# A change to a kernel

A Trainium2 kernel in raw Bass for eight cores. Each change is traced through the code before it is run; then its result is given, and at the end why.

## The inputs

From the reference program:

~~~python
D_MODEL = 2048
BATCH = 4
SEQ = 2048
DEPTH = 1
DEC_BATCH = 128
DEC_SEQ = 4
PAST_LEN = 16384
MIX_WIDTH = D_MODEL
C_CONV = MIX_WIDTH // 2
C_POOL = MIX_WIDTH - C_CONV
CONV_HEADS = 8
CONV_HEAD_DIM = C_CONV // CONV_HEADS
CONV_WIDTH = 31
POOL_WINDOWS = (2, 4, 8, 16)
N_POOL_GROUPS = len(POOL_WINDOWS)
POOL_GROUP = C_POOL // N_POOL_GROUPS
MAX_WINDOW = max(POOL_WINDOWS)
D_FF = 4 * D_MODEL
N_META = 16
EPS = 1e-6
def setup_inputs(seed: int = 0) -> dict:
    key = jax.random.key(seed)
    ks = jax.random.split(key, 20)
    f32 = jnp.float32
    n = lambda k, s, sc: jax.random.normal(k, s, f32) * sc
    return {
        "x_prompt": n(ks[0], (BATCH, SEQ, D_MODEL), 1.0),
        "x_sample": n(ks[1], (DEC_BATCH, DEC_SEQ, D_MODEL), 1.0),
        "state_conv": n(ks[2], (DEPTH, DEC_BATCH, CONV_WIDTH - 1, C_CONV), 0.5),
        "state_pool": n(ks[3], (DEPTH, DEC_BATCH, MAX_WINDOW - 1, C_POOL), 1.0),
        "meta_tokens": n(ks[4], (N_META, D_MODEL), 1.0),
        "norm_mix_g": 1.0 + n(ks[5], (DEPTH, D_MODEL), 0.02),
        "w_in": n(ks[6], (DEPTH, D_MODEL, 2 * C_CONV + C_POOL), D_MODEL ** -0.5),
        "w_dw": n(ks[7], (DEPTH, CONV_WIDTH, C_CONV), CONV_WIDTH ** -0.5),
        "b_dw": n(ks[8], (DEPTH, C_CONV), 0.02),
        "conv_ln_g": 1.0 + n(ks[9], (DEPTH, C_CONV), 0.02),
        "conv_ln_b": n(ks[10], (DEPTH, C_CONV), 0.02),
        "w_pool": n(ks[11], (DEPTH, N_POOL_GROUPS, POOL_GROUP, POOL_GROUP), POOL_GROUP ** -0.5),
        "pool_scale": 1.0 + n(ks[12], (DEPTH, C_POOL), 0.1),
        "w_out": n(ks[13], (DEPTH, C_CONV + C_POOL, D_MODEL), (C_CONV + C_POOL) ** -0.5),
        "norm_ffn_g": 1.0 + n(ks[14], (DEPTH, D_MODEL), 0.02),
        "w_up": n(ks[15], (DEPTH, D_MODEL, D_FF), D_MODEL ** -0.5),
        "w_down": n(ks[16], (DEPTH, D_FF, D_MODEL), D_FF ** -0.5),
        "final_norm_g": 1.0 + n(ks[17], (D_MODEL,), 0.02),
    }
~~~

## The kernel

This version passes the check below. Parts that the changes do not touch are left out, as marked.

~~~python
import contextlib
import numpy as np
import concourse.bass as bass
import concourse.mybir as mybir
from concourse.bass_utils import run_bass_kernel_spmd
F32 = mybir.dt.float32
BF16 = mybir.dt.bfloat16
AF = mybir.ActivationFunctionType
ALU = mybir.AluOpType
D = 2048
NPR = 1024
NH = 30
NS = 64
NSEQ = 16
PC = NH + NPR
NCOL = PC + NS
NTOK = NPR + NS
# ... lines 18 to 21 left out
UW = 1608
RW = 1600
XW = PC + NSEQ * 19
NR = 9
ARENA_BYTES = 212800
def bc(ap, dims):
    return bass.AP(ap.tensor, ap.offset, [list(ap.ap[0])] + [list(d) for d in dims])
TB = [(0, 512), (512, 512), (1024, 94)]
TBK = [(0, 512), (512, 512), (1024, 64)]
# ... lines 31 to 45 stand in the diff
    xs0_d = dr("xs0", [8, 128, 1024])
# ... lines 47 to 53 stand in the diff
    wpool_d = dr("w_pool", [128, 4 * 2 * 256])
    gv_d = dr("gv", [128, 48])
    prm_d = dr("prm", [128, 32])
    tap_d = dr("tap", [128, 8 * 4 * 8])
# ... lines 58 to 67 left out
    with contextlib.ExitStack() as st:
        arena = st.enter_context(nc.sbuf_tensor("arena", [128, ARENA_BYTES // 4], F32))
        psum = st.enter_context(nc.psum_tensor("psum", [128, 8, 512], F32))
        sem = lambda n: st.enter_context(nc.semaphore(n))
        def view(off, dtype, nelem):
            nb = nelem * (4 if dtype == F32 else 2)
            assert off % 4 == 0 and nb % 4 == 0 and off + nb <= ARENA_BYTES, (off, nb)
            v = arena[:, off // 4:(off + nb) // 4]
            return v if dtype == F32 else v.bitcast(dtype)
# ... lines 77 to 86 left out
        o_ring = alloc(NR * 4096)
        o_ht = alloc(16 * NCOL * 2)
        o_hc = alloc(16 * NTOK * 2)
        o_p = alloc(32768 + 3 * UW * 2)
        o_z = alloc(8 * NTOK * 4 + 3 * 2048 + NTOK * 4)
# ... lines 92 to 99 left out
        onesf = view(o_onesf, F32, 128)
        onesb = view(o_onesb, BF16, 128)
        GV = view(o_gv, F32, 48).rearrange("p (k c) -> p k c", k=3)
        PRM = view(o_prm, F32, 32).rearrange("p (j k) -> p j k", j=8)
        TAP = view(o_tap, F32, 256).rearrange("p (j k) -> p j k", j=8)
        I32 = view(o_i32, F32, 32)
        EPSC = view(o_eps, F32, 1)
        WP = view(o_wp, BF16, 2048).rearrange("p (g k d) -> p g k d", g=4, k=2)
        RSB = view(o_rs, F32, NCOL)
# ... lines 109 to 114 stand in the diff
        HT = view(o_ht, BF16, 16 * NCOL).rearrange("p (c t) -> p c t", c=16)
        H2T = view(o_ht, BF16, 16 * NTOK).rearrange("p (c t) -> p c t", c=16)
        HC = view(o_hc, BF16, 16 * NTOK).rearrange("p (c t) -> p c t", c=16)
        AT = view(o_hc, BF16, 16 * NTOK).rearrange("p (c t) -> p c t", c=16)
# ... lines 119 to 127 stand in the diff
        U = [view(o_u + s * UW * 2, BF16, UW) for s in range(3)]
        R = [view(o_z + q * RW * 2, BF16, RW) for q in range(4)]
        C32 = [view(o_c32 + s * NTOK * 4, F32, NTOK) for s in range(2)]
        V = view(o_v, F32, NTOK)
        CB = view(o_cb, BF16, NTOK)
        CSQ = view(o_cb + NTOK * 2, BF16, NTOK)
        WT = [view(o_wt + s * 2048, BF16, 1024).rearrange("p (q k m) -> p q k m", q=4, k=8) for s in range(2)]
        SIG = [view(o_sig + s * NCOL * 4, F32, NCOL) for s in range(2)]
        X1 = [view(o_p + d * NTOK * 4, F32, NTOK) for d in range(8)] + [view(o_z + d * NTOK * 4, F32, NTOK) for d in range(8)]
        X1Q = [view(o_p, F32, 4 * NTOK), view(o_p + 16 * NTOK, F32, 4 * NTOK), view(o_z, F32, 4 * NTOK), view(o_z + 16 * NTOK, F32, 4 * NTOK)]
        RR = [view(o_z + 8 * NTOK * 4 + s * 2048, F32, 512) for s in range(3)]
        SQL = [view(o_z + 8 * NTOK * 4 + s * 2304, F32, 576) for s in range(2)]
        ACC = view(o_z + 8 * NTOK * 4 + 3 * 2048, F32, NTOK)
# ... lines 141 to 164 stand in the diff
                    unit((kind, j, tb), "dve")
                if kind == "cv":
                    unit((kind, j, tb), "act")
                if kind == "ln":
# ... lines 169 to 174 left out
        for d, tb in WO_ORDER:
# ... lines 176 to 194 left out
        unit(("ss", 2, 0), "act")
        for q in range(4):
            unit(("dc", q), "dve")
# ... lines 198 to 220 stand in the diff
        s_gv, s_par, s_wp = sem("gv_in"), sem("par_in"), sem("wp_in")
        s_hist = [sem("hist_in%d" % i) for i in range(3)]
        s_xh = [sem("xhist_in%d" % i) for i in range(2)]
        s_xr = [sem("xr_in%d" % i) for i in range(7)]
        s_r = sem("r_in")
        s_const = sem("const_ready")
        s_sq, s_acc = sem("square"), sem("sum_step")
# ... lines 228 to 233 stand in the diff
        s_h2, s_at = sem("h2_ready"), sem("at_done")
        s_y, s_out, s_copy = sem("y_ready"), sem("y_out"), sem("hist_out")
        s_yg = sem("y_times_g")
        def sync_program():
            eng = nc.sync
# ... lines 239 to 246 stand in the diff
            eng.dma_start(out=TAP, in_=tap_d.rearrange("p (j k) -> p j k", j=8)).then_inc(s_par, 16)
# ... lines 248 to 254 stand in the diff
                eng.dma_start(out=XB[k % 2][:, PC:XW], in_=xph_d[7 - k]).then_inc(s_xh[k % 2], 16)
            def load_r(j):
                eng.wait_ge(s_read["dve"], max(RANK[("a", j, tb)] for tb in range(3)))
                eng.wait_ge(s_u, j + 1)
                if j >= 1:
                    eng.wait_ge(s_unit, done(("cv", j - 1, 2)))
                for q in range(4):
                    eng.dma_start(out=R[q], in_=bc(U[j % 3][32 * q:32 * q + 32, :], [[2, 4], [1, RW]])).then_inc(s_r, 16)
# ... lines 263 to 285 left out
            for k, (c0, n) in enumerate((CA, CB0)):
                for d in range(0, 16, 2):
                    eng.wait_ge(s_y, 16 * k + d + 2)
                    src = X1Q[d // 4].rearrange("p (d t) -> p d t", d=4)[:, d % 4:d % 4 + 2, c0:c0 + n]
# ... lines 290 to 292 left out
            for q in range(4):
                eng.wait_ge(s_y, 33 + q)
                src = X1Q[q].rearrange("p (d t) -> p d t", d=4)[:, :, c0:c0 + n]
                eng.dma_start(out=y_d[:, 4 * q:4 * q + 4, c0:c0 + n], in_=src).then_inc(s_out, 16)
                n_out += 1
            eng.wait_ge(s_out, 16 * n_out)
            eng.wait_ge(s_copy, 32)
        def gpsimd_program():
# ... lines 301 to 308 stand in the diff
                    g, i = divmod(b - BLK_UP, 32)
                    src = wup_d[16 * g + i] if i < 16 else wdn_d[16 * g + i - 16]
                if b >= NR:
                    eng.wait_ge(s_unit, LAST[b - NR])
                eng.dma_start(out=RING[b % NR], in_=src).then_inc(s_w[b % NR], 16)
            def load_hist(j):
                if j >= 3:
                    eng.wait_ge(s_r, 64 * (j - 2))
                eng.dma_start(out=U[j % 3][:, PC:PC + NSEQ * 34], in_=uch_d[j]).then_inc(s_hist[j % 3], 16)
            def sig_times_rs(j, tb):
                c0, n = TB[tb]
# ... lines 320 to 352 stand in the diff
                        sig_times_rs(j, tb)
                if kind in "gax":
                    load_w(NR + n)
# ... lines 356 to 360 left out
            eng.wait_ge(s_unit, done(("up", NG - 1, GF - 1, 2)))
            for i in range(NLATE):
                eng.dma_start(out=WL[i], in_=wdn_d[64 - NLATE + i]).then_inc(s_wl[i], 16)
# ... lines 364 to 376 stand in the diff
                b = begin(name)
                for c in range(16):
                    ins = eng.matmul(bank(b, n), W16[slot][:, c, :], HT[:, c, c0:c0 + n], start=(c == 0), stop=(c == 15))
                ins.then_inc(s_unit, 1)
            def sum_squares(k, tb, src, steps):
                c0, n = (TBK if k else TB)[tb]
# ... lines 383 to 419 stand in the diff
                for tb, (c0, n) in enumerate(TBK):
                    b = begin(("cv", j, tb))
                    for k in range(8):
                        o = c0 + 8 * (k // 2) + k % 2
                        for q in range(4):
                            dst = psum[32 * q:32 * q + 32, b, 0:n]
                            if tb < 2:
                                rhs = R[q][:, o:o + n]
                            else:
                                dst = dst.rearrange("p (s t) -> p s t", s=NSEQ)
                                rhs = bc(R[q][:, PC - 1024 + o:], [[34, NSEQ], [1, 4]])
                            ins = eng.matmul(dst, WT[j % 2][:, q, k, :], rhs, start=(k == 0), stop=(k == 7))
# ... lines 432 to 439 left out
            def pool_mm(gi):
                eng.wait_ge(s_wp, 16)
                eng.wait_ge(s_pool, 8 - 2 * gi)
                for tb, (c0, n) in enumerate(TBK):
                    for oc in range(2):
                        b = begin(("pm", gi, oc, tb))
                        for kc in range(2):
                            src = PD[(7 - 2 * gi - kc) % 4]
                            if tb < 2:
                                out, rhs = bank(b, n), src[:, NH + c0:NH + c0 + n]
                            else:
                                out = bank(b, n).rearrange("p (s t) -> p s t", s=NSEQ)
                                rhs = bc(src[:, PC + 15:], [[19, NSEQ], [1, 4]])
                            ins = eng.matmul(out, WP[:, gi, kc, oc * 128:(oc + 1) * 128], rhs, start=(kc == 0), stop=(kc == 1))
# ... lines 454 to 467 stand in the diff
                    n += 1
                    for tb in range(3):
                        proj((kind, j, tb), slot, tb)
# ... lines 471 to 491 left out
            for g in range(NG):
                for f in range(GF):
                    slot = weights(BLK_UP + 32 * g + f)
                    for tb, (c0, n) in enumerate(TBK):
# ... lines 496 to 499 left out
                        for c in range(16):
                            ins = eng.matmul(bank(b, n), W16[slot][:, c, :], H2T[:, c, c0:c0 + n], start=(c == 0), stop=(c == 15))
# ... lines 502 to 542 left out
            for q in range(4):
                c0, n = CC0
                b = begin(("dc", q))
                for i in range(4):
                    wd = last_block(4 * q + i)
                    ins = last_down(bank(b)[:, n * i:n * i + n], wd, c0, n)
                    if q == 0 and i == 2:
                        last_squares(0, CB0[0], CB0[1], ACC_B)
                ins.then_inc(s_unit, 1)
            b = begin(("ss", 2, 3))
            eng.wait_ge(s_acc, ACC_C)
            for i in range(4):
# ... lines 555 to 561 stand in the diff
            if d > 0:
                na += 1
            ACC_STEP[(1, d, tb)] = na
        SQ_LAST, ACC_LAST = {}, {}
        for k, rows in (("a", 16), ("b", 16), ("c", 4)):
            for i in range(rows):
# ... lines 568 to 571 left out
                ACC_LAST[(k, i)] = na
        ACC_A, ACC_B, ACC_C = ACC_LAST[("a", 15)], ACC_LAST[("b", 15)], ACC_LAST[("c", 3)]
        def scalar_program():
# ... lines 575 to 581 stand in the diff
                b = got(("ss", k, tb))
# ... lines 583 to 603 stand in the diff
                eng.activation(out=SIG[j % 2][:, c0:c0 + n], in_=SIG[j % 2][:, c0:c0 + n], func=AF.Sigmoid).then_inc(s_sig, 1)
            tables = lambda name: eng.preload_act_table_set(name)
            LOGEXP, SIGM = "natural_log_exp_and_others", "sigmoid_and_others"
# ... lines 607 to 628 stand in the diff
                if j >= 2:
                    eng.wait_ge(s_ct, j - 1)
                if j >= 1:
                    eng.wait_ge(s_unit, done(("e2", j - 1, 2)))
                for tb, (c0, n) in enumerate(TBK):
                    b = got(("cv", j, tb))
                    eng.activation(out=CB[:, c0:c0 + n], in_=bank(b, n), func=AF.Identity, bias=bias).then_inc(s_cb, 1)
# ... lines 636 to 654 left out
            for kind, j in MAIN:
# ... lines 656 to 668 left out
                if kind == "pm":
                    for tb, (c0, n) in enumerate(TBK):
                        for oc in range(2):
                            b = got(("pm", j, oc, tb))
                            jo = 2 * j + oc
                            eng.activation(out=HC[:, 8 + jo, c0:c0 + n], in_=bank(b, n), func=AF.Identity, scale=PRM[:, jo, 3:4]
                                           ).then_inc(s_read["act"], 1)
            tables(LOGEXP)
            def square(k, d, tb):
                c0, n = TBK[tb]
                i = SQ_STEP[(k, d, tb)]
                if d == 0:
# ... lines 681 to 687 stand in the diff
            for d, tb in WO_ORDER:
                c0, n = TBK[tb]
                eng.wait_ge(s_read["dve"], RANK[("wo", d, tb)])
# ... lines 691 to 729 left out
            for q in range(4):
                eng.wait_ge(s_read["dve"], RANK[("dc", q)])
                src = X1Q[q].rearrange("p (d t) -> p d t", d=4)[:, :, c0:c0 + n]
                dst = SQL[q % 2][:, 0:512] if q else ACC4
# ... lines 734 to 736 left out
                if q < 3:
                    eng.wait_ge(s_sq, SQ_LAST[("c", q)])
                    times_g(q)
            last_rsqrt(3, c0, n)
            eng.wait_ge(s_sq, SQ_LAST[("c", 3)])
            times_g(3)
        def vector_program():
# ... lines 744 to 750 stand in the diff
                if acc_n[0]:
# ... lines 752 to 789 stand in the diff
                    eng.tensor_tensor(out=U[j % 3][:, c0:c0 + n], in0=bank(b, n), in1=SIG[j % 2][:, c0:c0 + n], op=ALU.mult
                                      ).then_inc(s_read["dve"], 1)
                else:
                    eng.tensor_tensor(out=UFP[:, j, :], in0=bank(b, 94), in1=SIG[j % 2][:, 1024:NCOL], op=ALU.mult
                                      ).then_inc(s_read["dve"], 1)
                    eng.wait_ge(s_read["dve"], RANK[("a", j, 2)])
                    eng.tensor_copy(U[j % 3][:, 1024:PC], UFP[:, j, 0:30])
                    eng.wait_ge(s_hist[j % 3], 16 * (j // 3 + 1))
                    eng.tensor_copy(bc(U[j % 3][:, PC + 30:], [[34, NSEQ], [1, 4]]),
                                    UFP[:, j, 30:94].rearrange("p (s t) -> p s t", s=NSEQ)).then_inc(s_u, 1)
            def pool_in(j, tb):
                c0, n = TB[tb]
                k = 7 - j
                b = got(("x", j, tb))
                if k >= 2:
                    eng.wait_ge(s_pool, k - 1)
                if tb < 2:
                    eng.tensor_tensor(out=XB[k % 2][:, c0:c0 + n], in0=bank(b, n), in1=RSB[:, c0:c0 + n], op=ALU.mult
                                      ).then_inc(s_read["dve"], 1)
                else:
                    eng.tensor_tensor(out=XFP[:, j, :], in0=bank(b, 94), in1=RSB[:, 1024:NCOL], op=ALU.mult
                                      ).then_inc(s_read["dve"], 1)
                    eng.wait_ge(s_read["dve"], RANK[("x", j, 2)])
                    eng.tensor_copy(XB[k % 2][:, 1024:PC], XFP[:, j, 0:30])
                    eng.wait_ge(s_xh[k % 2], 16 * (k // 2 + 1))
                    eng.tensor_copy(bc(XB[k % 2][:, PC + 15:], [[19, NSEQ], [1, 4]]),
                                    XFP[:, j, 30:94].rearrange("p (s t) -> p s t", s=NSEQ)).then_inc(s_xb, 1)
            pstep = [0]
            def pooling(j):
                k = 7 - j
                w = WINDOWS[j // 2]
                X, src = XB[k % 2], XB[k % 2]
                eng.wait_ge(s_xb, k + 1)
                if k >= 1:
                    eng.wait_ge(s_pool, k)
                for i in range(1, j // 2 + 2):
                    sh, lo = 2 ** (i - 1), 2 ** i - 1
                    dst = SAB[(i - 1) % 2]
                    if i > 1:
                        eng.wait_ge(s_pstep, pstep[0])
                    eng.tensor_tensor(out=dst[:, lo:XW], in0=src[:, lo:XW], in1=src[:, lo - sh:XW - sh], op=ALU.add
                                      ).then_inc(s_pstep, 1)
                    pstep[0] += 1
                    src = dst
                eng.wait_ge(s_pstep, pstep[0])
                if k >= 4:
                    eng.wait_ge(s_unit, done(("pm", (11 - k) // 2, 1, 2)))
                eng.scalar_tensor_tensor(out=PD[k % 4][:, NH:XW], in0=src[:, NH:XW], scalar=1.0 / w, in1=X[:, NH:XW],
                                         op0=ALU.mult, op1=ALU.subtract).then_inc(s_pool, 1)
            def taps(j):
                if j >= 2:
                    eng.wait_ge(s_unit, done(("cv", j - 2, 2)))
                eng.tensor_tensor(out=WT[j % 2].rearrange("p q k m -> p (q k) m"), in0=bc(I32, [[0, 32], [1, 32]]),
                                  in1=bc(TAP[:, j, :], [[1, 32], [0, 32]]), op=ALU.mult).then_inc(s_wt, 1)
# ... lines 844 to 850 stand in the diff
                                      ).then_inc(s_read["dve"], 1)
                    eng.tensor_tensor(out=V[:, c0:c0 + n], in0=bank(be, n), in1=V[:, c0:c0 + n], op=ALU.subtract
                                      ).then_inc(s_read["dve"], 1)
            def normalise(j):
                eng.wait_ge(s_rstd, j + 1)
                eng.wait_ge(s_read["dve"], RANK[("e2", j, 2)])
                eng.scalar_tensor_tensor(out=C32[j % 2], in0=C32[j % 2], scalar=PRM[:, j, 1:2], in1=V, op0=ALU.mult, op1=ALU.mult
                                         ).then_inc(s_z, 1)
            def silu(j):
                eng.wait_ge(s_sg, j + 1)
# ... lines 861 to 884 stand in the diff
                    step = {"g": gate, "a": glu, "x": pool_in}[kind]
                    step(j, 0)
                    if due is not None:
# ... lines 888 to 987 left out
def kernel(x_prompt, x_sample, state_conv, state_pool, meta_tokens, norm_mix_g, w_in, w_dw, b_dw,
# ... lines 989 to 995 left out
    tap = np.zeros((32, CC), np.float32)
    tap[0:31] = f(w_dw)[0]
    tap = f(tap.reshape(4, 4, 2, 8, 4, 32).transpose(5, 1, 3, 4, 0, 2).reshape(128, 256))
# ... lines 999 to 1005 stand in the diff
    wpl = f(f(w_pool)[0].reshape(4, 2, 128, 256).transpose(2, 0, 1, 3).reshape(128, 2048))
    in_maps = []
    for i in range(8):
# ... lines 1009 to 1014 left out
        xt = f(xin.T).reshape(16, 128, NCOL)
        part = lambda a, k: f(a.reshape(16 // k, k, 128, a.shape[2]).transpose(0, 2, 1, 3).reshape(16 // k, 128, k * a.shape[2]))
        sc = f(state_conv[0, 16 * i:16 * i + 16])
        sp = f(state_pool[0, 16 * i:16 * i + 16])
        uch = np.zeros((8, 128, NSEQ, 34), np.float32)
        uch[:, :, :, 0:30] = sc.transpose(2, 0, 1).reshape(8, 128, NSEQ, 30)
        xph = np.zeros((8, 128, NSEQ, 19), np.float32)
# ... lines 1022 to 1028 stand in the diff
    if "nc" not in _NC_CACHE:
        _NC_CACHE["nc"] = build()
    res = run_bass_kernel_spmd(_NC_CACHE["nc"], in_maps, core_ids=list(range(8)))
    outs = res.results
# ... lines 1033 to 1054 left out
~~~

## The check

Each version is built for the chip and then run in the instruction-level simulator with its race detector on. The run must end, and the outputs must be finite and agree with the reference within bounds. A version can fail by a data race, a semaphore race, a deadlock, NaN or inf, wrong values, a read of memory that it has not written, or a refusal by the build. The simulator fills memory that was never written with NaN and refuses most reads of bytes that still belong to an earlier tile.

## Change 1, to the kernel above

~~~diff
--- before.py
+++ after.py
@@ -31,15 +31,16 @@
 NG, GF = 4, 16
 CA, CB0, CC0 = (512, 576), (0, 384), (384, 128)
 NLATE = 7
-FIRST = [("g", 0), ("a", 0), ("g", 1), ("a", 1), ("g", 2)]
-MAIN = [("x", 7), ("x", 6), ("cv", 0), ("g", 3), ("ln", 0), ("a", 3), ("cv", 1), ("x", 5), ("ln", 1), ("g", 4),
-        ("cv", 2), ("a", 4), ("ln", 2), ("pm", 3), ("x", 4), ("cv", 3), ("g", 5), ("ln", 3), ("a", 5), ("cv", 4), ("pm", 2), ("g", 6),
+FIRST = [("g", 0), ("g", 1), ("a", 0), ("a", 1)]
+MAIN = [("x", 6), ("g", 2), ("cv", 0), ("a", 2), ("ln", 0), ("g", 3), ("cv", 1), ("a", 3), ("ln", 1), ("x", 5), ("cv", 2),
+        ("g", 4), ("ln", 2), ("pm", 3), ("a", 4), ("x", 4), ("cv", 3), ("g", 5), ("ln", 3), ("a", 5), ("cv", 4), ("pm", 2), ("g", 6),
         ("ln", 4), ("a", 6), ("cv", 5), ("x", 3), ("ln", 5), ("g", 7), ("cv", 6), ("a", 7), ("ln", 6), ("x", 2), ("x", 1),
         ("cv", 7), ("pm", 1), ("ln", 7), ("x", 0), ("pm", 0)]
-CHUNKS = FIRST + [("a", 2)] + [it for it in MAIN if it[0] in "gax"]
-MIXED = [("a", 2, 0), ("g", 0, 2), ("a", 2, 1), ("a", 0, 2), ("g", 1, 2), ("a", 1, 2), ("g", 2, 2), ("a", 2, 2)]
+CHUNKS = FIRST + [("x", 7)] + [it for it in MAIN if it[0] in "gax"]
 ROW = {"a": 0, "g": CC, "x": 2 * CC}
-GATE_ORDER = [(j, tb) for tb in range(3) for j in range(3)] + [(j, tb) for j in range(3, 8) for tb in range(3)]
+GATE_FIRST = [(0, 0), (0, 2), (0, 1), (1, 0), (1, 2), (1, 1)]
+GATE_ORDER = GATE_FIRST + [(j, tb) for j in range(2, 8) for tb in range(3)]
+JOIN, SUM0, SUM2 = 5, 1, 7
 def build():
     nc = bass.Bass("TRN2", target_bir_lowering=False)
     dr = lambda n, s, k="ExternalInput": nc.dram_tensor(n, s, F32, kind=k).ap()
@@ -47,7 +48,8 @@
     xs1_d = dr("xs1", [8, 128, 1024])
     xs2_d = dr("xs2", [128, 16 * 94])
     xr_d = dr("xr", [4, 128, 4 * NTOK])
-    win_d = dr("w_in", [24, 128, D])
+    wq_d = dr("w_first", [4, 128, D])
+    win_d = dr("w_in", [20, 128, D])
     wout_d = dr("w_out", [16, 128, D])
     wup_d = dr("w_up", [64, 128, D])
     wdn_d = dr("w_down", [64, 128, D])
@@ -109,6 +111,7 @@
         UFP = view(o_ufp, F32, 752).rearrange("p (j t) -> p j t", j=8)
         XFP = view(o_xfp, F32, 752).rearrange("p (j t) -> p j t", j=8)
         RING = [view(o_ring + s * 4096, BF16, D) for s in range(NR)]
+        WQ = view(o_ring, BF16, 4 * D).rearrange("p (n q e) -> p n q e", n=4, q=4)
         W16 = [r.rearrange("p (c e) -> p c e", c=16) for r in RING]
         WL = [view(o_ht + i * 4096, BF16, D) for i in range(NLATE)]
         WL16 = [r.rearrange("p (c e) -> p c e", c=16) for r in WL]
@@ -119,9 +122,11 @@
         XS0 = view(o_hc, F32, 16 * 512).rearrange("p (c t) -> p c t", c=16)
         XS1 = view(o_p, F32, 16 * 512).rearrange("p (c t) -> p c t", c=16)
         XS2 = view(o_z, F32, 16 * 94).rearrange("p (c t) -> p c t", c=16)
-        SQA = [view(o_z + 6016 + s * 2048, F32, 512) for s in range(4)]
+        SQP = [view(o_z + 6016 + s * 4096, F32, 1024) for s in range(2)]
         SQ2 = view(o_z + 6016 + 8192, F32, 16 * 94)
-        ACCA = view(o_z + 6016 + 8192 + 6016, F32, NCOL)
+        ACCP = [view(o_z + 20224 + s * 4096, F32, 1024) for s in range(2)]
+        ACC2 = view(o_z + 28416, F32, 94)
+        AF2 = [view(o_hc + s * NCOL * 4, F32, NCOL) for s in range(2)]
         XB = [view(o_p + s * XW * 4, F32, XW) for s in range(2)]
         SAB = [view(o_p + (2 + s) * XW * 4, F32, XW) for s in range(2)]
         PD = [view(o_p + 4 * XW * 4 + s * XW * 2, BF16, XW) for s in range(4)]
@@ -141,24 +146,35 @@
         ACC4 = ACC[:, 512:1024]
         def bank(b, n=512):
             return psum[:, b, 0:n]
-        units, RANK = {}, {}
+        units, RANK, BANK, PREV = {}, {}, {}, {}
         reader_of, count = [], {"act": 0, "dve": 0}
-        def unit(name, engine):
-            units[name] = len(reader_of)
-            count[engine] += 1
+        last_in = [None] * 8
+        OPEN_UNITS, LATER = 15, (4, 5, 6, 0, 7, 3, 1, 2)
+        def unit(name, engine, b=None, reads=1):
+            n = len(reader_of)
+            if b is None:
+                b = LATER[(n - OPEN_UNITS) % 8]
+            units[name] = n
+            count[engine] += reads
             reader_of.append((engine, count[engine]))
             RANK[name] = count[engine]
-        for kind, j in FIRST[:2]:
-            unit((kind, j, 0), "dve")
-        unit(("ss", 0, 0), "act")
-        for kind, j in FIRST[2:]:
-            unit((kind, j, 0), "dve")
-        for kind, j in FIRST:
-            unit((kind, j, 1), "dve")
-        unit(("ss", 0, 1), "act")
-        unit(("ss", 0, 2), "act")
-        for name in MIXED:
-            unit(name, "dve")
+            BANK[name], PREV[name] = b, last_in[b]
+            last_in[b] = reader_of[-1]
+        for n, (kind, j) in enumerate(FIRST):
+            unit((kind, j, 0), "dve", n)
+        unit(("ss", 0, 0), "act", 7)
+        unit(("ss", 0, 2), "act", 2)
+        unit("four", "dve", 1, reads=4)
+        for n, (kind, j) in enumerate(FIRST):
+            units[(kind, j, 2)] = units["four"]
+            RANK[(kind, j, 2)] = RANK["four"] - 3 + n
+            BANK[(kind, j, 2)] = BANK["four"]
+        for (kind, j), b in zip(FIRST, (4, 5, 6, 0)):
+            unit((kind, j, 1), "dve", b)
+        unit(("ss", 0, 1), "act", 7)
+        for tb, b in enumerate((3, 1, 2)):
+            unit(("x", 7, tb), "dve", b)
+        assert len(reader_of) == OPEN_UNITS
         for kind, j in MAIN:
             for tb in range(3):
                 if kind in "gax":
@@ -198,23 +214,32 @@
         unit(("ss", 2, 3), "act")
         def done(name):
             return units[name] + 1
-        LAST = [done((kind, j, 2)) for kind, j in CHUNKS]
+        LAST = [max(done((kind, j, tb)) for tb in range(3)) for kind, j in CHUNKS]
         LAST += [done(("wo", d, 2)) for d in range(16)]
         for g in range(NG):
             LAST += [done(("up", g, f, 2)) for f in range(GF)]
             if g < NG - 1:
                 LAST += [done(("dn", g, d, 2)) for d in range(16)]
         BLK_WO, BLK_UP = 24, 40
+        HTD, SQN, ACN = {}, {}, {}
+        for tb in range(2):
+            for p in range(8):
+                late = 9 if tb else p >= 5
+                HTD[(tb, p)] = SQN[(tb, p)] = p + 1 + late
+                ACN[(tb, p)] = p + (11 if tb else 4 * (p >= 4))
+        SQN[2], ACN[2] = 6, 7
         GI = {jt: n + 1 for n, jt in enumerate(GATE_ORDER)}
         RSI = {}
         for k in range(3):
             for tb in range(3):
                 RSI[(k, tb)] = 3 * k + tb + 1
+        RSI[(0, 2)], RSI[(0, 1)] = 2, 3
         RSI[(2, 1)], RSI[(2, 2)], RSI[(2, 0)], RSI[(2, 3)] = 7, 8, 9, 10
         s_unit = sem("unit_done")
         s_read = {"act": sem("act_read_bank"), "dve": sem("dve_read_bank")}
         s_w = [sem("w_in%d" % i) for i in range(NR)]
         s_wl = [sem("w_late_in%d" % i) for i in range(NLATE)]
+        s_wq = [sem("w_first_in%d" % i) for i in range(4)]
         s_x0 = [sem("x0_in%d" % i) for i in range(8)]
         s_x1 = [sem("x1_in%d" % i) for i in range(8)]
         s_x2 = sem("x2_in")
@@ -228,6 +253,7 @@
         s_hta, s_htd = sem("ht_act"), sem("ht_dve")
         s_ln0, s_rs = sem("ln_of_ss"), sem("rs_ready")
         s_sig, s_sgr = sem("sigmoid"), sem("sig_rs")
+        s_gl = sem("first_glu")
         s_u, s_xb, s_pstep, s_pool = sem("u_done"), sem("xb_done"), sem("pool_step"), sem("pool_done")
         s_wt, s_cb, s_m2 = sem("wt_ready"), sem("cb_ready"), sem("mu_sq")
         s_lv, s_rstd, s_z, s_sg, s_ct = sem("ln_v"), sem("rstd"), sem("z_ready"), sem("silu_gate"), sem("ct_ready")
@@ -239,8 +265,8 @@
             eng.dma_start(out=GV, in_=gv_d.rearrange("p (k c) -> p k c", k=3)).then_inc(s_gv, 16)
             for i in range(8):
                 eng.dma_start(out=XS0[:, 2 * i:2 * i + 2, :], in_=xs0_d[i].rearrange("p (c t) -> p c t", c=2)).then_inc(s_x0[i], 16)
-            eng.wait_ge(s_w[3], 16)
-            eng.dma_start(out=XS2, in_=xs2_d.rearrange("p (c t) -> p c t", c=16)).then_inc(s_x2, 16)
+                if i == 3:
+                    eng.dma_start(out=XS2, in_=xs2_d.rearrange("p (c t) -> p c t", c=16)).then_inc(s_x2, 16)
             for i in range(8):
                 eng.dma_start(out=XS1[:, 2 * i:2 * i + 2, :], in_=xs1_d[i].rearrange("p (c t) -> p c t", c=2)).then_inc(s_x1[i], 16)
             eng.dma_start(out=PRM, in_=prm_d.rearrange("p (j k) -> p j k", j=8)).then_inc(s_par, 16)
@@ -248,7 +274,7 @@
             eng.dma_start(out=I32, in_=i32_d).then_inc(s_par, 16)
             def load_xhist(k):
                 if k == 0:
-                    eng.wait_ge(s_acc, 34)
+                    eng.wait_ge(s_acc, ACN[(1, 7)])
                     eng.wait_ge(s_hta, 16)
                 if k >= 2:
                     eng.wait_ge(s_pool, k - 1)
@@ -301,8 +327,7 @@
             eng = nc.gpsimd
             def load_w(b):
                 if b < BLK_WO:
-                    kind, j = CHUNKS[b]
-                    src = win_d[b]
+                    src = win_d[b - 4]
                 elif b < BLK_UP:
                     src = wout_d[b - BLK_WO]
                 else:
@@ -320,33 +345,26 @@
                 eng.wait_ge(s_sig, GI[(j, tb)])
                 eng.tensor_tensor(out=SIG[j % 2][:, c0:c0 + n], in0=SIG[j % 2][:, c0:c0 + n], in1=RSB[:, c0:c0 + n], op=ALU.mult
                                   ).then_inc(s_sgr, 1)
-            load_w(0)
+            for q in range(4):
+                eng.dma_start(out=WQ[:, :, q, :], in_=wq_d[q].rearrange("p (n e) -> p n e", n=4)).then_inc(s_wq[q], 16)
             eng.memset(onesf, 1.0).then_inc(s_const, 1)
             eng.memset(onesb, 1.0 / 128.0).then_inc(s_const, 1)
             eng.memset(EPSC, EPS).then_inc(s_const, 1)
             for s in range(3):
                 eng.memset(U[s][:, PC + NSEQ * 34:UW], 0.0).then_inc(s_const, 1)
-            eng.wait_ge(s_x0[4], 16)
-            load_w(1)
-            eng.wait_ge(s_x0[7], 16)
-            for b in range(2, 5):
-                load_w(b)
-            for j, tb in GATE_ORDER[:2]:
-                sig_times_rs(j, tb)
-            eng.wait_ge(s_x1[4], 16)
+            eng.wait_ge(s_x1[2], 16)
+            load_w(4)
+            eng.wait_ge(s_x1[6], 16)
             load_w(5)
+            for j in range(3):
+                load_hist(j)
             eng.wait_ge(s_x1[7], 16)
             load_w(6)
-            for j in range(3):
-                load_hist(j)
+            eng.dma_start(out=WP, in_=wpool_d.rearrange("p (g k d) -> p g k d", g=4, k=2)).then_inc(s_wp, 16)
             load_w(7)
             load_w(8)
-            eng.dma_start(out=WP, in_=wpool_d.rearrange("p (g k d) -> p g k d", g=4, k=2)).then_inc(s_wp, 16)
-            for j, tb in GATE_ORDER[2:9]:
-                sig_times_rs(j, tb)
-            for n in range(6):
-                load_w(NR + n)
-            n = 6
+            eng.wait_ge(s_r, 64)
+            n = 0
             for kind, j in MAIN:
                 if kind == "g":
                     for tb in range(3):
@@ -364,13 +382,12 @@
         def tensor_program():
             eng = nc.tensor
             def begin(name):
-                n = units[name]
-                if n >= 8:
-                    engine, rank = reader_of[n - 8]
+                if PREV[name]:
+                    engine, rank = PREV[name]
                     eng.wait_ge(s_read[engine], rank)
-                return n % 8
+                return BANK[name]
             def weights(b):
-                eng.wait_ge(s_w[b % NR], 16 * (b // NR + 1))
+                eng.wait_ge(s_w[b % NR], 16 * (b // NR + (b % NR >= 4)))
                 return b % NR
             def proj(name, slot, tb):
                 c0, n = TB[tb]
@@ -383,37 +400,57 @@
                 b = begin(("ss", k, tb))
                 eng.wait_ge(s_acc, steps)
                 eng.matmul(bank(b, n), onesf, src[:, c0:c0 + n], start=True, stop=True).then_inc(s_unit, 1)
+            def sum_pairs(tb):
+                b = begin(("ss", 0, tb))
+                eng.wait_ge(s_acc, ACN[(tb, 7)])
+                eng.matmul(bank(b), onesf, ACCP[tb][:, 0:512], start=True, stop=False)
+                eng.matmul(bank(b), onesf, ACCP[tb][:, 512:1024], start=False, stop=True).then_inc(s_unit, 1)
+            def scaled(tb, c):
+                if c % 2 == 0:
+                    eng.wait_ge(s_hta, 8 * tb + c // 2 + 1)
+                else:
+                    eng.wait_ge(s_htd, HTD[(tb, c // 2)])
             eng.wait_ge(s_const, 6)
-            slot = weights(0)
-            b = begin((FIRST[0][0], FIRST[0][1], 0))
             for c in range(16):
-                if c % 2 == 0:
-                    eng.wait_ge(s_hta, c // 2 + 1)
-                else:
-                    eng.wait_ge(s_htd, c // 2 + 1)
-                ins = eng.matmul(bank(b), W16[slot][:, c, :], HT[:, c, 0:512], start=(c == 0), stop=(c == 15))
-            ins.then_inc(s_unit, 1)
-            for n in range(1, 5):
-                kind, j = FIRST[n]
-                proj((kind, j, 0), weights(n), 0)
-                if n == 1:
-                    sum_squares(0, 0, ACCA, 15)
-            for c in range(16):
-                if c % 2 == 0:
-                    eng.wait_ge(s_hta, 8 + c // 2 + 1)
-                else:
-                    eng.wait_ge(s_htd, 9 + c // 2 + 1)
-                for n in range(5):
-                    kind, j = FIRST[n]
-                    b = begin((kind, j, 1)) if c == 0 else units[(kind, j, 1)] % 8
-                    ins = eng.matmul(bank(b), W16[n][:, c, :], HT[:, c, 512:1024], start=(c == 0), stop=(c == 15))
+                if c % 4 == 0:
+                    eng.wait_ge(s_wq[c // 4], 16)
+                scaled(0, c)
+                for n, (kind, j) in enumerate(FIRST):
+                    b = begin((kind, j, 0))
+                    ins = eng.matmul(bank(b), W16[n][:, c, :], HT[:, c, 0:512], start=(c == 0), stop=(c == 15))
                     if c == 15:
                         ins.then_inc(s_unit, 1)
-            sum_squares(0, 1, ACCA, 34)
-            sum_squares(0, 2, ACCA, 34)
-            slot = weights(5)
-            for name in MIXED:
-                proj(name, CHUNKS.index(name[:2]), name[2])
+            for c in range(16):
+                scaled(1, c)
+                for n, (kind, j) in enumerate(FIRST):
+                    if n == 3 and c < JOIN:
+                        continue
+                    b = begin((kind, j, 1)) if c == (JOIN if n == 3 else 0) else BANK[(kind, j, 1)]
+                    for k in range(JOIN + 1) if n == 3 and c == JOIN else (c,):
+                        ins = eng.matmul(bank(b), W16[n][:, k, :], HT[:, k, 512:1024], start=(k == 0), stop=(k == 15))
+                    if c == 15:
+                        ins.then_inc(s_unit, 1)
+                if c == SUM0:
+                    sum_pairs(0)
+                if c == SUM2:
+                    b = begin(("ss", 0, 2))
+                    eng.wait_ge(s_acc, ACN[2])
+                    eng.matmul(bank(b, 94), onesf, ACC2, start=True, stop=True).then_inc(s_unit, 1)
+                    b = begin("four")
+                    for n in range(4):
+                        for k in range(16):
+                            ins = eng.matmul(bank(b)[:, 94 * n:94 * n + 94], W16[n][:, k, :], HT[:, k, 1024:NCOL], start=(k == 0),
+                                             stop=(k == 15))
+                    ins.then_inc(s_unit, 1)
+            slot = weights(4)
+            b = begin(("x", 7, 0))
+            for c in range(16):
+                ins = eng.matmul(bank(b), W16[slot][:, c, :], HT[:, c, 0:512], start=(c == 0), stop=(c == 15))
+                if c == 7:
+                    sum_pairs(1)
+            ins.then_inc(s_unit, 1)
+            proj(("x", 7, 1), slot, 1)
+            proj(("x", 7, 2), slot, 2)
             def conv(j):
                 eng.wait_ge(s_wt, j + 1)
                 eng.wait_ge(s_r, 64 * (j + 1))
@@ -454,14 +491,14 @@
                         ins.then_inc(s_unit, 1)
             def out_part(d, tb, slot, chunks, first, last):
                 c0, n = TBK[tb]
-                b = begin(("wo", d, tb)) if first else units[("wo", d, tb)] % 8
+                b = begin(("wo", d, tb)) if first else BANK[("wo", d, tb)]
                 for c in chunks:
                     ins = eng.matmul(bank(b, n), W16[slot][:, c, :], HC[:, c, c0:c0 + n], start=(first and c == chunks[0]),
                                      stop=(last and c == chunks[-1]))
                 if last:
                     ins.then_inc(s_unit, 1)
             most = [0, 1, 2, 3, 4, 5, 6] + list(range(10, 16))
-            n = 6
+            n = 5
             for kind, j in MAIN:
                 if kind in "gax":
                     slot = weights(n)
@@ -555,7 +592,7 @@
                 ins = eng.matmul(bank(b, 128), onesf, ACC4[:, 128 * i:128 * i + 128], start=(i == 0), stop=(i == 3))
             ins.then_inc(s_unit, 1)
         ACC_STEP, SQ_STEP = {}, {}
-        na, ns = 34, 33
+        na, ns = 18, 17
         for d, tb in WO_ORDER:
             ns += 1
             SQ_STEP[(1, d, tb)] = ns
@@ -575,7 +612,7 @@
             eng = nc.scalar
             def got(name):
                 eng.wait_ge(s_unit, done(name))
-                return units[name] % 8
+                return BANK[name]
             def rsqrt_row(k, tb):
                 c0, n = (TBK if k else TB)[tb]
                 i = RSI[(k, tb)]
@@ -583,21 +620,18 @@
                 eng.activation(out=RSB[:, c0:c0 + n], in_=bank(b, n), func=AF.Ln, scale=1.0 / D, bias=EPSC).then_inc(s_read["act"], 1)
                 eng.wait_ge(s_read["act"], RANK[("ss", k, tb)])
                 eng.activation(out=RSB[:, c0:c0 + n], in_=RSB[:, c0:c0 + n], func=AF.Exp, scale=-0.5).then_inc(s_rs, 1)
-            def prepare(tb, src, s_in, base):
-                for c in range(16):
-                    if c % 2 == 0:
-                        eng.wait_ge(s_in[c // 2], 16)
-                        eng.activation(out=HT[:, c, 512 * tb:512 * tb + 512], in_=src[:, c, :], func=AF.Identity,
-                                       scale=GV[:, 0, c:c + 1]).then_inc(s_hta, 1)
-                    if c == 0:
-                        dst = ACCA[:, 512 * tb:512 * tb + 512]
-                    else:
-                        dst = SQA[c % 4]
-                        if c >= 5:
-                            eng.wait_ge(s_acc, (0 if tb == 0 else 19) + c - 4)
-                        elif tb == 1:
-                            eng.wait_ge(s_acc, 15)
-                    eng.activation(out=dst, in_=src[:, c, :], func=AF.Square).then_inc(s_sq, 1)
+            def prepare(tb, p):
+                src = (XS0, XS1)[tb]
+                eng.wait_ge((s_x0, s_x1)[tb][p], 16)
+                eng.activation(out=HT[:, 2 * p, 512 * tb:512 * tb + 512], in_=src[:, 2 * p, :], func=AF.Identity,
+                               scale=GV[:, 0, 2 * p:2 * p + 1]).then_inc(s_hta, 1)
+                if p >= 3:
+                    eng.wait_ge(s_acc, ACN[(tb, p - 2)])
+                elif p >= 1 and tb == 1:
+                    eng.wait_ge(s_acc, ACN[(0, 7)])
+                dst = SQP[p % 2] if p else ACCP[tb]
+                eng.activation(out=dst, in_=src[:, 2 * p:2 * p + 2, :].rearrange("p c t -> p (c t)"), func=AF.Square
+                               ).then_inc(s_sq, 1)
             def sigmoid(j, tb):
                 c0, n = TB[tb]
                 eng.wait_ge(s_read["dve"], RANK[("g", j, tb)])
@@ -607,22 +641,21 @@
             tables(LOGEXP)
             eng.wait_ge(s_gv, 16)
             eng.wait_ge(s_const, 3)
-            prepare(0, XS0, s_x0, 0)
-            rsqrt_row(0, 0)
+            for p in range(8):
+                prepare(0, p)
+                if p == 4:
+                    eng.wait_ge(s_x2, 16)
+                    eng.activation(out=SQ2.rearrange("p (c t) -> p c t", c=16), in_=XS2, func=AF.Square).then_inc(s_sq, 1)
+            for p in range(8):
+                prepare(1, p)
+                if p == 1:
+                    rsqrt_row(0, 0)
+                if p == 5:
+                    rsqrt_row(0, 2)
+            rsqrt_row(0, 1)
             tables(SIGM)
-            sigmoid(0, 0)
-            sigmoid(1, 0)
-            eng.wait_ge(s_x2, 16)
-            eng.activation(out=SQ2.rearrange("p (c t) -> p c t", c=16), in_=XS2, func=AF.Square).then_inc(s_sq, 1)
-            prepare(1, XS1, s_x1, 17)
-            sigmoid(2, 0)
-            tables(LOGEXP)
-            rsqrt_row(0, 1)
-            rsqrt_row(0, 2)
-            tables(SIGM)
-            for tb in (1, 2):
-                for j in range(3):
-                    sigmoid(j, tb)
+            for j, tb in GATE_FIRST:
+                sigmoid(j, tb)
             eng.wait_ge(s_par, 48)
             def conv_out(j):
                 bias = PRM[:, j, 0:1]
@@ -681,7 +714,7 @@
                     dst = ACC[:, c0:c0 + n]
                 else:
                     dst = RR[i % 3][:, 0:n]
-                    if i > 36:
+                    if i > 20:
                         eng.wait_ge(s_acc, ACC_BEFORE[i - 3])
                 eng.activation(out=dst, in_=X1[d][:, c0:c0 + n], func=AF.Square).then_inc(s_sq, 1)
             ACC_BEFORE = {i: ACC_STEP[key] for key, i in SQ_STEP.items()}
@@ -744,7 +777,7 @@
             eng = nc.vector
             def got(name):
                 eng.wait_ge(s_unit, done(name))
-                return units[name] % 8
+                return BANK[name]
             acc_n = [0]
             def add_square(dst, src, i):
                 eng.wait_ge(s_sq, i)
@@ -752,38 +785,57 @@
                     eng.wait_ge(s_acc, acc_n[0])
                 eng.tensor_tensor(out=dst, in0=dst, in1=src, op=ALU.add).then_inc(s_acc, 1)
                 acc_n[0] += 1
-            def prepare(tb, src, s_in, base):
-                for c in range(16):
-                    if tb == 1 and c == 8:
-                        gate(2, 0)
-                    if c % 2 == 1:
-                        eng.wait_ge(s_in[c // 2], 16)
-                        eng.tensor_scalar(out=HT[:, c, 512 * tb:512 * tb + 512], in0=src[:, c, :], scalar1=GV[:, 0, c:c + 1],
-                                          scalar2=None, op0=ALU.mult).then_inc(s_htd, 1)
-                    if c >= 1:
-                        add_square(ACCA[:, 512 * tb:512 * tb + 512], SQA[c % 4], base + c + 1)
+            def prepare(tb, p):
+                src = (XS0, XS1)[tb]
+                eng.wait_ge((s_x0, s_x1)[tb][p], 16)
+                eng.tensor_scalar(out=HT[:, 2 * p + 1, 512 * tb:512 * tb + 512], in0=src[:, 2 * p + 1, :],
+                                  scalar1=GV[:, 0, 2 * p + 1:2 * p + 2], scalar2=None, op0=ALU.mult).then_inc(s_htd, 1)
+                for i in ([p - 1] if p >= 2 else []) + ([7] if p == 7 else []):
+                    add_square(ACCP[tb], SQP[i % 2], SQN[(tb, i)])
             def prepare_last():
                 eng.wait_ge(s_x2, 16)
                 eng.tensor_tensor(out=HT[:, :, 1024:NCOL], in0=XS2, in1=bc(GV[:, 0, :], [[1, 16], [0, 94]]), op=ALU.mult
                                   ).then_inc(s_htd, 1)
                 for h in (8, 4, 2, 1):
-                    eng.wait_ge(s_sq, 17)
+                    eng.wait_ge(s_sq, SQN[2])
                     eng.wait_ge(s_acc, acc_n[0])
-                    dst = SQ2[:, 0:94 * h] if h > 1 else ACCA[:, 1024:NCOL]
+                    dst = SQ2[:, 0:94 * h] if h > 1 else ACC2
                     eng.tensor_tensor(out=dst, in0=SQ2[:, 0:94 * h], in1=SQ2[:, 94 * h:188 * h], op=ALU.add).then_inc(s_acc, 1)
                     acc_n[0] += 1
+            def columns(name, n):
+                off = 94 * FIRST.index(name[:2]) if name[:2] in FIRST and name[2] == 2 else 0
+                return psum[:, got(name), off:off + n]
             def gate(j, tb):
                 c0, n = TB[tb]
-                b = got(("g", j, tb))
+                src = columns(("g", j, tb), n)
                 eng.wait_ge(s_rs, RSI[(0, tb)])
-                if j >= 2:
+                if j in (2, 3):
+                    eng.wait_ge(s_gl, 3 * (j - 1))
+                elif j >= 4:
                     eng.wait_ge(s_read["dve"], RANK[("a", j - 2, tb)])
-                eng.tensor_tensor(out=SIG[j % 2][:, c0:c0 + n], in0=bank(b, n), in1=RSB[:, c0:c0 + n], op=ALU.mult
+                eng.tensor_tensor(out=SIG[j % 2][:, c0:c0 + n], in0=src, in1=RSB[:, c0:c0 + n], op=ALU.mult
                                   ).then_inc(s_read["dve"], 1)
+            def scale_a(j, tb):
+                c0, n = TB[tb]
+                src = columns(("a", j, tb), n)
+                eng.wait_ge(s_rs, RSI[(0, tb)])
+                eng.tensor_tensor(out=AF2[j][:, c0:c0 + n], in0=src, in1=RSB[:, c0:c0 + n], op=ALU.mult).then_inc(s_read["dve"], 1)
+            def first_glu(j):
+                for i, tb in enumerate((0, 2, 1)):
+                    c0, n = TB[tb]
+                    eng.wait_ge(s_sig, GI[(j, tb)])
+                    eng.wait_ge(s_read["dve"], RANK[("a", j, tb)])
+                    dst = U[j][:, c0:c0 + n] if tb < 2 else UFP[:, j, :]
+                    eng.tensor_tensor(out=dst, in0=AF2[j][:, c0:c0 + n], in1=SIG[j][:, c0:c0 + n], op=ALU.mult).then_inc(s_gl, 1)
+                eng.wait_ge(s_gl, 3 * j + 2)
+                eng.tensor_copy(U[j][:, 1024:PC], UFP[:, j, 0:30])
+                eng.wait_ge(s_hist[j], 16)
+                eng.tensor_copy(bc(U[j][:, PC + 30:], [[34, NSEQ], [1, 4]]),
+                                UFP[:, j, 30:94].rearrange("p (s t) -> p s t", s=NSEQ)).then_inc(s_u, 1)
             def glu(j, tb):
                 c0, n = TB[tb]
                 b = got(("a", j, tb))
-                eng.wait_ge(s_sgr, GI[(j, tb)])
+                eng.wait_ge(s_sgr, GI[(j, tb)] - len(GATE_FIRST))
                 if j >= 3:
                     eng.wait_ge(s_r, 64 * (j - 2))
                 if tb < 2:
@@ -844,7 +896,7 @@
             def centre(j):
                 for tb, (c0, n) in enumerate(TBK):
                     be = got(("e2", j, tb))
-                    bm = units[("mu", j, tb)] % 8
+                    bm = BANK[("mu", j, tb)]
                     eng.wait_ge(s_m2, 3 * j + tb + 1)
                     eng.wait_ge(s_read["act"], RANK[("cv", j, tb)])
                     eng.tensor_tensor(out=C32[j % 2][:, c0:c0 + n], in0=C32[j % 2][:, c0:c0 + n], in1=bank(bm, n), op=ALU.subtract
@@ -861,24 +913,35 @@
                 eng.scalar_tensor_tensor(out=HC[:, j, :], in0=C32[j % 2], scalar=PRM[:, j, 2:3], in1=V, op0=ALU.add, op1=ALU.mult
                                          ).then_inc(s_ct, 1)
             eng.wait_ge(s_gv, 16)
-            prepare(0, XS0, s_x0, 0)
-            for j in range(2):
-                gate(j, 0)
-                glu(j, 0)
-            prepare_last()
-            prepare(1, XS1, s_x1, 17)
-            for j in range(2):
-                gate(j, 1)
-                glu(j, 1)
-            gate(2, 1)
-            for kind, j, tb in MIXED:
-                if kind == "g":
-                    gate(j, tb)
-                else:
-                    glu(j, tb)
+            for p in range(8):
+                prepare(0, p)
+                if p == 4:
+                    prepare_last()
+            for p in range(8):
+                prepare(1, p)
+                if p == 1:
+                    gate(0, 0)
+                    gate(1, 0)
+                if p == 2:
+                    scale_a(0, 0)
+                if p == 3:
+                    scale_a(1, 0)
+                if p == 6:
+                    for step in (gate, scale_a):
+                        for j in range(2):
+                            step(j, 2)
+            for step in (gate, scale_a):
+                for j in range(2):
+                    step(j, 1)
+            first_glu(0)
+            pool_in(7, 0)
+            first_glu(1)
+            pool_in(7, 1)
+            pool_in(7, 2)
             eng.wait_ge(s_par, 48)
             taps(0)
             taps(1)
+            pooling(7)
             due = None
             for kind, j in MAIN:
                 if kind in "gax":
@@ -999,7 +1062,9 @@
     i32 = f(np.repeat(np.eye(32, dtype=np.float32), 4, axis=0))
     cols = lambda w, cb: w.reshape(16, 128, w.shape[1] // cb, cb).transpose(2, 1, 0, 3).reshape(w.shape[1] // cb, 128, 16 * cb)
     win = cols(f(w_in)[0], 128)
-    win = f(win[[ROW[kind] // 128 + j for kind, j in CHUNKS]])
+    win = win[[ROW[kind] // 128 + j for kind, j in CHUNKS]]
+    wq = f(win[0:4].reshape(4, 128, 4, 512).transpose(2, 1, 0, 3).reshape(4, 128, D))
+    win = f(win[4:])
     wout = f(cols(f(w_out)[0], 128))
     wup = f(cols(f(w_up)[0], 128))
     wdn = f(f(w_down)[0].reshape(4, 16, 128, 16, 128).transpose(0, 3, 2, 1, 4).reshape(64, 128, D))
@@ -1022,7 +1087,7 @@
         xph[:, :, :, 0:15] = sp.transpose(2, 0, 1).reshape(8, 128, NSEQ, 15)
         in_maps.append({
             "xs0": part(xt[:, :, 0:512], 2), "xs1": part(xt[:, :, 512:1024], 2), "xs2": part(xt[:, :, 1024:NCOL], 16)[0],
-            "xr": part(xt[:, :, NH:NCOL], 4), "w_in": win, "w_out": wout, "w_up": wup, "w_down": wdn, "w_pool": wpl,
+            "xr": part(xt[:, :, NH:NCOL], 4), "w_first": wq, "w_in": win, "w_out": wout, "w_up": wup, "w_down": wdn, "w_pool": wpl,
             "gv": gv, "prm": prm, "tap": tap, "i32": i32, "uch": uch.reshape(8, 128, NSEQ * 34), "xph": xph.reshape(8, 128, NSEQ * 19),
             "sc": sc, "sp": sp,
         })
~~~

### Trace

1. Hunks in order.
   - Schedule: FIRST becomes g0, g1, a0, a1; x7 is chunk 4; MIXED goes; GATE_FIRST, JOIN, SUM0 and SUM2 arrive.
   - DRAM: `w_first` is added and `w_in` falls to 20 blocks.
   - Views: WQ on ring slots 0-3; SQP, ACCP and ACC2 in `o_z`; AF2 in `o_hc`.
   - Units: banks come from BANK/PREV, and "four" has 4 reads.
   - Tables: LAST, HTD, SQN, ACN, RSI; semaphores `s_wq` and `s_gl`.
   - Sync: XS2 is loaded earlier and the xhist wait becomes ACN[(1,7)].
   - Pool queue: WQ loads, a new `s_r` wait, n from 0.
   - TensorE, ScalarE and VectorE openings are rewritten.
   - Host: `wq` is packed.

2. Does `s_unit` rise in the numbering of `units`? Numbering: tb0 projections 0-3, ss00 4, ss02 5, four 6, tb1 projections 7-10, ss01 11, x7 12-14, which satisfies the assert of 15. TensorE increments: four at c=15 of tb0 (1-4), `sum_pairs(0)` at c=1 (5), ss02 and four at c=7 (6, 7), tb1 at c=15 (8-11), `sum_pairs(1)` at c=7 inside x7 (12), then x7 (13-15). The sequences agree.

3. DVE reader ranks: tb0 1-4, four 5-8, tb1 9-12, x7 13-15. VectorE runs gate(0,0), gate(1,0), scale_a(0,0), scale_a(1,0), then gate, gate, scale_a, scale_a for tb2, the same for tb1, then pool_in(7). `RANK["four"] - 3 + n` gives 5, 6, 7, 8 in that order. ACT ranks 1, 2, 3 for ss00, ss02, ss01 match RSI 1, 2, 3.

4. Bank reuse. Bank 2 (ss02) waits for dve 3, the read of a0 tb0. Bank 1 (four) waits for dve 2. Bank 0 (a1 tb1) waits for dve 1. Bank 7 (ss01) waits for act 1. x7 takes bank 3 after dve 4, bank 1 after dve 8 and bank 2 after act 2. Unit 15 takes LATER[0]=4 after dve 9. Each previous reader is covered.

5. Can the four `start` groups in bank 1 spoil each other? The Trainium skill's PSUM page says `first_mm` clears bits over the bank, not data. Groups run one after another over columns 94n to 94n+94 (376 in all), so none is open when the next starts. The x7 group stays open in bank 3 while the sum uses bank 7; different banks.

6. Counters. `s_sq`: tb0 p0-4 give 1-5, SQ2 gives 6, p5-7 give 7-9, tb1 gives 10-17. SQN(0,5)=7, SQN(1,0)=10, SQN[2]=6, and ns=17. `s_acc`: adds at p2, p3, p4 give 1-3, the tree gives 4-7, p5 and p6 give 8 and 9, p7 gives 10 and 11; tb1 ends at 18. ACN(0,4)=8, ACN(0,7)=11, ACN[2]=7, ACN(1,7)=18, and na=18. `s_htd`: 1-5, the tail 6, then 7-9, then 10-17; HTD(0,5)=7 and HTD(1,0)=10 agree. "four" reads the tail columns of HT after `scaled(1, 7)`, htd 13, above 6.

7. SQP reuse: ScalarE at p=3 waits for ACN(tb,1), so the add of p=1 has read SQP[1]. In tb1, p=1 and p=2 wait for 11, which covers tb0's p7 and p6. ACCP[1] is a separate buffer. The first add waits for SQN(tb,1), later on the ScalarE stream than the square that wrote ACCP[tb].

8. Is there a cycle in the opening? VectorE after p=1 needs rs 1, hence ss00, hence TensorE at c=1 of tb1: hta 9, htd 10 and acc 11, all raised earlier. ScalarE p=3 needs acc 12, added in VectorE p=2 after those gates. TensorE at c=7 needs dve 3 (after p=2) and htd 13 (p=3). ScalarE's ss02 row after p=5 needs unit 6, whose needs end at p=3. VectorE at p=6 needs unit 7 and rs 2. ScalarE p=7 needs acc 16, added in VectorE p=6 ahead of its gates. `gate(0, 1)` needs rs 3, hence ss01 inside x7, which needs slot 4, loaded behind x1 only. No cycle appears.

9. AF2 covers 8944 bytes of XS0. Might ScalarE still read XS0? `scale_a` waits for rs 1, raised after all of `prepare(0, p)`. HC rows 8 and up start at 17408 bytes, beyond AF2. The xhist load into XS1 bytes waits for acc 18 and hta 16. XB writes follow `first_glu(0)`, which waits for sigmoids issued after every ScalarE square.

10. `load_r` waits on `s_read` of "a", but U[0] and U[1] are now written under `s_gl`. `s_u` is raised by the last copy of `first_glu`, behind all U writes in VectorE's FIFO, and `load_r` has `eng.wait_ge(s_u, j + 1)`. The UFP read waits for `3 * j + 2`, the tb2 product. R lands on XS2 and SQP only after `s_u` reaches 1, when their readers are finished.

11. Gates later: SIG reuse by gate(2) waits for `s_gl` 3 and gate(3) for 6. `s_sgr` is now raised from g2 on, and glu subtracts 6, so GI 7 becomes 1.

12. Weights. WQ slot n, quarter q holds chunks 4q to 4q+3, matching the host transpose and the wait at c%4==0. FP32 to BF16 runs on the Pool queue, where the DMA page places casts. Slots 0-3 first count at b=9: 16*(1+0); slot 4 at b=4: 16*(0+1); b=13 needs 32. Load 9 waits for LAST[0]=8, done(g0,1). CHUNKS is 5+19=24, and `win_d[b - 4]` reaches index 19. The Pool loop ends with n=19 if the hidden line increments it; the tail that loads block 28 onward is left out.

13. The added Pool wait `s_r >= 64` needs `load_r(0)`, hence `s_u` 1, hence hist 0 and the sigmoids; hist 0 is issued before the wait. Tensor MAIN can use blocks 5 and 6 meanwhile.

14. Space: ACC2 ends at `o_z`+28792, inside 45312. The offsets of SIG, C32 and WT are in lines left out, so whether SIG avoids the enlarged ACCP is not visible. WT is written after rs 3, by which time every sum has been read.

15. pooling(7) is explicit and `due` starts None, so k=0 precedes x6. x5 and x4 keep their place between the same cv items.

16. No printed line yields a failure. The riskiest new access is AF2 over XS0, closed by the `s_rs` wait in `scale_a`; next is `load_r` on U[0], closed by `s_u`. What remains open is the unseen offset of SIG and the unseen Pool tail. The forecast is a pass.

Verdict before the run: it passes the check (chance of passing: 82 in 100).

### Result

The version passed the check. It also gave the right result on a Trainium2 chip.

## Why change 1 passed

A near version failed with a data race:

~~~text
RaceCondition: Single-core race (core 0)
READ(arena) without proper synchronization with prior op WRITE(arena) which is Activation instruction #15, but this READ is only synchronized with Activation instructions through #11.
Prior Instruction I-10701 : ACT Activation out=[dt.float32@arena_set+43192:[[53200, 128], [1, 1024]]] in=[dt.float32@arena_set+28520:[[53200, 128], [1, 1024]], 0, 1, 0] func=ActivationFunctionType.Square  update:S[square]++1
[cut]
~~~

From that version to this one:

~~~diff
--- before.py
+++ after.py
@@ -227,6 +227,6 @@
                 late = 9 if tb else p >= 5
                 HTD[(tb, p)] = SQN[(tb, p)] = p + 1 + late
-                ACN[(tb, p)] = p + (11 if tb else 4 * (p >= 5))
-        SQN[2], ACN[2] = 6, 8
+                ACN[(tb, p)] = p + (11 if tb else 4 * (p >= 4))
+        SQN[2], ACN[2] = 6, 7
         GI = {jt: n + 1 for n, jt in enumerate(GATE_ORDER)}
         RSI = {}
~~~

The weakest place is the shared `s_acc` count while the tail tree runs inside the tb 0 opening. VectorE's adds for p=2, 3 and 4 raise it to 1, 2 and 3. The four additions of `prepare_last` after p=4 make it 7. The add of square 4, issued at p=5, is therefore the 8th.

ScalarE rewrites `SQP[0]` at p=6 after `eng.wait_ge(s_acc, ACN[(tb, p - 2)])`. `4 * (p >= 4)` makes `ACN[(0, 4)]` 8, so that add has read the buffer first.

The near version's `p >= 5` made it 4, which the tree's first addition already meets. The square of p=6 could then overwrite `SQP[0]` unread. The message fits: a Square of 1024 elements is activation #15, and the read is synchronised through #11. The square of SQ2, count 6 of `s_sq`, is four activations before the square of p=6. The reader is likely the add of square 4, which the message does not print. The near `ACN[2]` of 8 made no difference to TensorE, which had already waited for 11 in `sum_pairs(0)`.

The rule comes from the code and the message: a buffer that one engine reads and another rewrites may be rewritten only once its last read is known complete; here the count that this read raises shows it.

The trace in hindsight. The forecast was right. Step 6 decided it: it ran the adds in VectorE's order and obtained `ACN(0,4)=8`, the value the near version lacked. Step 7 tied these counts to SQP reuse, though it showed only p=3 and the first tb 1 trips, not p=6. Step 12's Pool tail and step 14's offsets of SIG rested on left-out lines; the clean run settles both for the simulator, and the chip run gave the right result.

To carry over. When other additions on the same semaphore are inserted into a loop, recount in the engine's issue order the value that each buffer's last read raises, especially for the trip whose add is issued one iteration later, after the insertion.
